# A change to a kernel

A Trainium2 kernel in Tile for eight cores. Each change is traced through the code before it is run; then its result is given, and at the end why.

## The inputs

From the reference program:

~~~python
D_MODEL = 2048
BATCH = 1
SEQ = 128
DEPTH = 1
DEC_BATCH = 1
DEC_SEQ = 256
PAST_LEN = 128
GRID_W = 64
HEAD_DIM = 128
D_MIX = D_MODEL
D_ATTN = D_MIX // 2
D_CONV = D_MIX - D_ATTN
N_HEADS = D_ATTN // HEAD_DIM
N_KV_HEADS = 2
GQA_GROUP = N_HEADS // N_KV_HEADS
D_KV = N_KV_HEADS * HEAD_DIM
CONV_WIDTH = 3
N_EXPERTS = 16
EC_CAPACITY_FACTOR = 2
D_FF_EXPERT = D_MODEL // 2
Q_BLOCK = 128
ROPE_THETA = 10000.0
RMS_EPS = 1e-6
D_IN_PROJ = D_ATTN + 2 * D_KV + 3 * D_CONV
N_MOD = 6
kernel_name = "hybrid_attn_shortconv_ec_moe_dit_step"
_drawn_inputs = setup_float32
def setup_float32(seed: int = 0) -> dict:
    key = jax.random.key(0)
    ks = jax.random.split(key, 24)
    f32 = jnp.float32
    nrm = lambda k, shape, s: jax.random.normal(k, shape, f32) * s
    d_in_s = D_MODEL ** -0.5
    return {
        "x_prompt": nrm(ks[0], (BATCH, SEQ, D_MODEL), 1.0),
        "x_sample": nrm(ks[1], (DEC_BATCH, DEC_SEQ, D_MODEL), 1.0),
        "cache_k": nrm(ks[2], (DEC_BATCH, DEPTH, PAST_LEN, N_KV_HEADS, HEAD_DIM), 1.0),
        "cache_v": nrm(ks[3], (DEC_BATCH, DEPTH, PAST_LEN, N_KV_HEADS, HEAD_DIM), 1.0),
        "c": nrm(ks[4], (DEC_BATCH, D_MODEL), 1.0),
        "c_ctx": nrm(ks[5], (D_MODEL,), 1.0),
        "w_ada": nrm(ks[6], (DEPTH, D_MODEL, N_MOD * D_MODEL), 0.5 * d_in_s),
        "b_ada": nrm(ks[7], (DEPTH, N_MOD * D_MODEL), 0.02),
        "g_norm1": 1.0 + nrm(ks[8], (DEPTH, D_MODEL), 0.02),
        "w_in": nrm(ks[9], (DEPTH, D_MODEL, D_IN_PROJ), d_in_s),
        "g_q": 1.0 + nrm(ks[10], (DEPTH, HEAD_DIM), 0.02),
        "g_k": 1.0 + nrm(ks[11], (DEPTH, HEAD_DIM), 0.02),
        "conv_w": nrm(ks[12], (DEPTH, CONV_WIDTH, D_CONV), CONV_WIDTH ** -0.5),
        "g_attn_out": 1.0 + nrm(ks[13], (DEPTH, D_ATTN), 0.02),
        "g_conv_out": 1.0 + nrm(ks[14], (DEPTH, D_CONV), 0.02),
        "w_out": nrm(ks[15], (DEPTH, D_MIX, D_MODEL), D_MIX ** -0.5),
        "g_norm2": 1.0 + nrm(ks[16], (DEPTH, D_MODEL), 0.02),
        "w_router": nrm(ks[17], (DEPTH, D_MODEL, N_EXPERTS), d_in_s),
        "w_gate": nrm(ks[18], (DEPTH, N_EXPERTS, D_MODEL, D_FF_EXPERT), d_in_s),
        "w_up": nrm(ks[19], (DEPTH, N_EXPERTS, D_MODEL, D_FF_EXPERT), d_in_s),
        "w_down": nrm(ks[20], (DEPTH, N_EXPERTS, D_FF_EXPERT, D_MODEL), D_FF_EXPERT ** -0.5),
    }
def setup_float32(seed=0):
    import zlib
    import numpy as np
    out = dict(_drawn_inputs(seed))
    spreads = {}
    factors = {'g_norm1': 2.997, 'g_q': 8.0, 'g_attn_out': 8.0, 'g_conv_out': 8.0, 'g_norm2': 8.0}
    for name, (base, spread) in spreads.items():
        noise = np.random.default_rng([zlib.crc32(name.encode()), seed]).standard_normal(out[name].shape)
        drawn = base * np.exp(spread * noise) if base else spread * noise
        out[name] = __import__('jax').numpy.asarray(drawn.astype(out[name].dtype))
    for name, factor in factors.items():
        out[name] = (out[name] * factor).astype(out[name].dtype)
    return out
def setup_inputs():
    return {k: jnp.asarray(v).astype(jnp.bfloat16) for k, v in setup_float32(0).items()}
~~~

## The kernel

This version passes the check below. Parts that the changes do not touch are left out, as marked.

~~~python
import numpy as np
import ml_dtypes
from contextlib import ExitStack
from concourse import mybir
import concourse.bass as bass
from concourse.replica_groups import get_cc_xor_peer_info
BF = mybir.dt.bfloat16
F32 = mybir.dt.float32
F16 = mybir.dt.float16
ALU = mybir.AluOpType
ACTF = mybir.ActivationFunctionType
AX = mybir.AxisListType
ALL = ("core_a", "core_b", "hbm")
GROUPS = [list(range(8))]
EPS = 1e-6
def input_shard_spec():
    return {
        "g_norm2": (None, ALL),
        "w_out": (None, None, ALL),
        "w_router": (None, ALL, None),
        "w_gate": (None, ALL, None, None),
        "w_up": (None, ALL, None, None),
        "w_down": (None, ALL, None, None),
    }
def _tables():
    bf = np.zeros((128, 128 + 32), np.float32)
    bf[:, 0:128] = np.eye(128)
    bf[:, 128:160] = np.arange(1, 33)[None, :]
    cs = np.zeros((128, 2, 256), np.float32)
    t = np.arange(256)
    inv = (10000.0 ** (-np.arange(0, 64, 2, dtype=np.float32) / 64)).astype(np.float32)
    for d in range(128):
        pos = (t // 64) if d < 64 else (t % 64)
        ang = pos.astype(np.float32) * inv[d % 32]
        cs[d, 0] = np.cos(ang)
        cs[d, 1] = np.sin(ang)
    fc = np.zeros((128, 640), np.float32)
    fc[:, 0:512] = cs.reshape(128, 512)
    for d in range(128):
        i = d % 64
        if i < 32:
            fc[d + 32, 512 + d] = -1.0
        else:
            fc[d - 32, 512 + d] = 1.0
    rl = np.zeros((8, 128, 8), np.float32)
    for r in range(8):
        rl[r, :, 0] = r < 4
        rl[r, :, 1] = r >= 4
        kv = (r // 2) if r < 4 else 0
        rl[r, :, 2] = kv == 0
        rl[r, :, 3] = kv == 1
    return bf.astype(ml_dtypes.bfloat16), fc, rl
def kernel(tc, ins, outs):
    nc = tc.nc
    V, S, G, T, D = nc.vector, nc.scalar, nc.gpsimd, nc.tensor, nc.sync
    bf_np, fc_np, rl_np = _tables()
    bf_d = nc.inline_tensor(bf_np, name="tab_bf")
    fc_d = nc.inline_tensor(fc_np, name="tab_fc")
    rl_d = nc.inline_tensor(rl_np, name="tab_rl")
    SYNC = mybir.DependencyInfo(mybir.DependencyClass.Sync, mybir.DependencyReason.DATA)
    with ExitStack() as es:
        P1 = es.enter_context(tc.sbuf_pool(name="p1", bufs=1))
        W = es.enter_context(tc.sbuf_pool(name="w", bufs=15))
        B12 = es.enter_context(tc.sbuf_pool(name="b12", bufs=2))
        PS = es.enter_context(tc.psum_pool(name="ps", bufs=2))
        def big(name):
            return PS.tile([128, 1024], F32, name=name, tag="big", bufs=2)
        def sm(name, shape=None, dt=F32):
            return PS.tile(shape or [128, 512], dt, name=name, tag="sm", bufs=4)
        def f3(name, shape=None, dt=F32):
            return P1.tile(shape or [128, 2, 384], dt, name=name, tag="f3", bufs=7)
        def k1(name, shape, dt=F32):
            return P1.tile(shape, dt, name=name, tag="k1", bufs=6)
        def o15(name, shape=None, dt=F32):
            return P1.tile(shape or [128, 384], dt, name=name, tag="o15", bufs=8)
        bulk = []
        DEPTH = 4
        def bulk_dma(out, in_):
            i = D.dma_start(out=out, in_=in_)
            if len(bulk) >= DEPTH:
                tc.add_manual_dep(i.ins, bulk[-DEPTH].ins.name, SYNC, reason="pace")
            bulk.append(i)
            return i
        S.preload_act_table_set("natural_log_exp_and_others")
        pid = D.partition_id()
        pidg = G.partition_id()
        rows = P1.tile([128, 128], BF, name="rows")
        V.memset(rows[64:128, :], 0.0)
        tb = P1.tile([128, 160], BF, name="tb")
        D.dma_start(out=rows[0:16, :], in_=ins["c_ctx"].rearrange("(k p) -> k p", p=128))
        D.dma_start(out=rows[16:32, :], in_=ins["c"].rearrange("o (k p) -> (o k) p", p=128))
        D.dma_start(out=tb[:], in_=bf_d[:])
        x_sb = B12.tile([128, 3, 2048], BF, name="x_sb", tag="b12")
        bulk_dma(x_sb[:, 0, :], ins["x_prompt"][0])
        bulk_dma(x_sb[:, 1, :], ins["x_sample"][0, 0:128, :])
        bulk_dma(x_sb[:, 2, :], ins["x_sample"][0, 128:256, :])
        for b in range(2):
            G.dma_start(
                out=rows[48 + 6 * b : 54 + 6 * b, :],
                in_=ins["b_ada"][0].rearrange("(j c) -> j c", j=6)[:, bass.ds(pidg * 256 + b * 128, 128)],
            )
        G.dma_start(out=rows[32:48, :], in_=ins["g_norm1"].rearrange("o (k p) -> (o k) p", p=128))
        G.dma_start(out=rows[60:62, :], in_=ins["g_norm2"].rearrange("o (b p) -> (o b) p", p=128))
        G.dma_start(
            out=rows[62:64, :],
            in_=ins["g_attn_out"][0, bass.ds((pidg % 4) * 256, 256)].rearrange("(b p) -> b p", p=128),
        )
        G.dma_start(
            out=rows[64:66, :],
            in_=ins["g_conv_out"][0, bass.ds((pidg % 4) * 256, 256)].rearrange("(b p) -> b p", p=128),
        )
        for b in range(2):
            G.dma_start(
                out=rows[66 + 3 * b : 69 + 3 * b, :],
                in_=ins["conv_w"][0, :, bass.ds((pidg % 4) * 256 + b * 128, 128)],
            )
        G.dma_start(out=rows[72:73, :], in_=ins["g_q"][:, :])
        G.dma_start(out=rows[73:74, :], in_=ins["g_k"][:, :])
        role = P1.tile([128, 8], F32, name="role")
        G.dma_start(out=role[:], in_=rl_d[bass.ds(pidg, 1), :, :].rearrange("o p f -> (o p) f"))
        fc = f3("fc", [128, 640])
        G.dma_start(out=fc[:], in_=fc_d[:])
        ck = P1.tile([128, 2, 128], BF, name="ck")
        G.dma_start(out=ck[:], in_=ins["cache_k"][0, 0])
        cv = P1.tile([128, 2, 128], BF, name="cv")
        G.dma_start(out=cv[:], in_=ins["cache_v"][0, 0])
        wr = P1.tile([128, 2, 16], BF, name="wr")
        G.dma_start(out=wr[:], in_=ins["w_router"][0].rearrange("(b p) e -> p b e", p=128))
        ident = tb[:, 0:128]
        iot = tb[:, 128:160]
        cs = fc[:, 0:512].rearrange("p (a b) -> p a b", a=2)
        rotT = fc[:, 512:640]
        wav = ins["w_ada"][0].rearrange("(k p) c -> p k c", p=128)
        def load_cols(src, off, name):
            t = W.tile([128, 16, 256], BF, name=name, tag="w")
            for h in range(4):
                bulk_dma(t[:, 4 * h : 4 * h + 4, :], src[:, 4 * h : 4 * h + 4, bass.ds(off, 256)])
            return t
        wa = {}
        for j in (0, 1):
            wa[j] = load_cols(wav, pid * 256 + j * 2048, f"wa{j}")
        winv = ins["w_in"][0].rearrange("(k p) c -> p k c", p=128)
        role_r = pid // 4
        offs = [
            pid * 256 + role_r * 512,
            role_r * (pid + 2) * 256 + 1024,
            role_r * (pid + 5) * 256 + 1280,
        ]
        wi = [None] * 3
        for s in (1, 0, 2):
            wi[s] = load_cols(winv, offs[s], f"wi{s}")
        x_own = o15("x_own", [128, 3, 256], BF)
        D.dma_start(out=x_own[:, 0, :], in_=ins["x_prompt"][0, :, bass.ds(pid * 256, 256)])
        D.dma_start(
            out=x_own[:, 1:3, :],
            in_=ins["x_sample"][0, :, bass.ds(pid * 256, 256)].rearrange("(t p) c -> p t c", p=128),
        )
        for j in (3, 4, 2):
            wa[j] = load_cols(wav, pid * 256 + j * 2048, f"wa{j}")
        wo = W.tile([128, 16, 256], BF, name="wo", tag="w")
        wov = ins["w_out"][0].rearrange("(k p) c -> p k c", p=128)
        for h in range(4):
            bulk_dma(wo[:, 4 * h : 4 * h + 4, :], wov[:, 4 * h : 4 * h + 4, :])
        wa[5] = load_cols(wav, pid * 256 + 5 * 2048, "wa5")
        wg, wu, wd = {}, {}, {}
        for e in range(2):
            for nm, dst, src in (("g", wg, ins["w_gate"]), ("u", wu, ins["w_up"])):
                v = src[0, e].rearrange("(k p) f -> p k f", p=128)
                for c in range(4):
                    t = W.tile([128, 4, 1024], BF, name=f"w{nm}{e}{c}", tag="w")
# ... lines 171 to 173 left out
        for q in (3, 2, 1, 0):
            for e in range(2):
                wd[e, q] = W.tile([128, 8, 512], BF, name=f"wd{e}{q}", tag="w")
            v = [ins["w_down"][0, e].rearrange("(k p) f -> p k f", p=128) for e in range(2)]
            if q >= 2:
                for e in range(2):
                    for h in range(4):
                        bulk_dma(wd[e, q][:, 2 * h : 2 * h + 2, :], v[e][:, 2 * h : 2 * h + 2, q * 512 : q * 512 + 512])
            else:
                for a in (256, 0):
                    for e in range(2):
# ... lines 185 to 189 left out
        with tc.manual_schedule(engines={T.engine}):
            ones = P1.tile([128, 512], BF, name="ones")
            V.memset(ones[:], 1.0)
            onesf = P1.tile([128, 256], F32, name="onesf")
            V.memset(onesf[:], 1.0)
            epsc = P1.tile([128, 1], F32, name="epsc")
            V.memset(epsc[:], EPS)
            SC = 128 ** -0.5
            lsc = P1.tile([128, 1], F32, name="lsc")
            V.memset(lsc[:], float(np.log(SC)))
            ident16 = P1.tile([128, 128], F16, name="ident16")
            V.tensor_copy(ident16[:], ident)
            identf = P1.tile([128, 128], F32, name="identf")
            V.tensor_copy(identf[:], ident)
            affp = P1.tile([128, 2, 64], F32, name="affp")
            V.memset(affp[:], -1.0)
            hx = []
            for e in range(2):
                h_ = P1.tile([128, 8, 64], BF, name=f"hx{e}")
                V.memset(h_[:], 0.0)
                hx.append(h_)
            ss2 = P1.tile([128, 4], F32, name="ss2")
            V.memset(ss2[:], 0.0)
            def rstd_of(out, in_, n, bias=0.0):
                S.activation(out, in_, ACTF.Ln, bias=epsc[:], scale=1.0 / n)
                S.activation(out, out, ACTF.Exp, scale=-0.5, bias=bias)
            def warm(n):
                ps = sm("warm")
                for i in range(n):
                    T.matmul(ps[:], lhsT=ones[:, 0:128], rhs=ones[:], start=True, stop=True)
            ctp = sm("ctp", [128, 128], BF)
            T.transpose(ctp[:, 0:32], rows[0:32, :], ident[0:32, 0:32])
            cnd = P1.tile([128, 2, 16], F32, name="cnd")
            cndf = cnd[:].rearrange("p a b -> p (a b)")
            V.tensor_copy(cndf, ctp[:, 0:32])
            sg = P1.tile([128, 32], F32, name="sg")
# ... lines 226 to 228 left out
            silT = P1.tile([128, 16, 2], F16, name="silT")
            V.tensor_mul(silT[:].rearrange("p k c -> p c k"), cnd[:], sg[:].rearrange("p (c k) -> p c k", c=2))
            def mod_cols(js, name):
# ... lines 232 to 245 left out
                sb = P1.tile([128, m, 2, 2], F32, name=name)
# ... lines 247 to 253 left out
            ss1 = P1.tile([128, 2, 3], F32, name="ss1")
            r1 = P1.tile([128, 3], F32, name="r1")
            xT = B12.tile([128, 16, 384], F16, name="xT", tag="b12")
            for t in range(3):
# ... lines 258 to 269 left out
                rd = P1.tile([128, 128], F16, name="rd", tag="rd", bufs=2)
# ... lines 271 to 289 left out
            cols = P1.tile([128, 128], F32, name="cols")
# ... lines 291 to 300 left out
            mods = P1.tile([128, 8, 8], F32, name="mods")
            with tc.collective(replica_groups=GROUPS, shared_outs=[mods[:]], sems=1, stream="e1") as cc:
                inc = cc.remote_dma_broadcast_einops(
                    mods[:], mod1[:].rearrange("p m b c -> p (m b c)"), remote_sem=cc.sems[0], repeat="R p f -> S p R f"
                )
                cc.wait_inc(cc.sems[0], inc, acquire=[mods[:]])
            warm(6)
            modv = mods[:].rearrange("p r (m b c) -> p r m b c", m=2, b=2)
            A1 = P1.tile([128, 8, 2, 2], F32, name="A1")
# ... lines 310 to 318 left out
            hT = B12.tile([128, 16, 384], F16, name="hT", tag="b12")
# ... lines 320 to 328 left out
                        last_h = (V if e == "V" else G).tensor_scalar(hT[:, k, sl], xT[:, k, sl], sc_, sh_, ALU.mult, ALU.add)
# ... lines 330 to 333 left out
            def proj_start():
                ps = big("pj")
                return ps[:].rearrange("p (b n) -> p b n", b=2)
            def proj_blk(pv, s, b):
                for k in range(16):
                    T.matmul(
                        pv[:, b, 0:384],
                        lhsT=wi[s][:, k, b * 128 : b * 128 + 128],
                        rhs=hT[:, k, :],
                        start=(k == 0),
                        stop=(k == 15),
                    )
            def norm_sq(sqin, nm):
                sq = o15(nm + "sq", [128, 384], BF)
                S.activation(sq[:], sqin, ACTF.Square)
                return sq
            def norm_rope(src, sq, f, nm, bias):
                ssp = sm("ssp")
                T.matmul(ssp[:, 0:384], lhsT=ones[:, 0:128], rhs=sq[:], start=True, stop=True)
                rp = sm("rp")
                T.matmul(rp[:, 0:256], lhsT=rotT, rhs=src[:, 128:384], start=True, stop=True)
                rs = o15(nm + "rs")
                rstd_of(rs[:], ssp[:, 0:384], 128, bias)
                rt = o15(nm + "rt", [128, 256])
                G.tensor_tensor(src[:, 128:384], src[:, 128:384], cs[:, 0], ALU.mult)
                V.tensor_tensor(rt[:], rp[:, 0:256], cs[:, 1], ALU.mult)
                V.tensor_tensor(src[:, 128:384], src[:, 128:384], rt[:], ALU.add)
                V.tensor_tensor(f, src[:], rs[:], ALU.mult)
# ... lines 362 to 369 left out
            kpr = P1.tile([128, 2, 128], F32, name="kpr")
# ... lines 371 to 376 left out
            kf = P1.tile([128, 384], F16, name="kf")
# ... lines 378 to 380 left out
            def q_blk(b):
                u = o15(f"qu{b}")
                sq = norm_sq(pq[:, b, 0:384], f"q{b}")
                V.tensor_scalar_mul(u[:], pq[:, b, 0:384], gqc)
                S.activation(qraw[:, b, :], pq[:, b, 0:384], ACTF.Copy, scale=role[:, 1:2])
                return u, sq
# ... lines 387 to 396 left out
            with tc.issue_after(last_v.ins):
                def pick(out, a, b_, shape, nm):
                    tmp = P1.tile(shape, F32, name=nm, tag="pk", bufs=4)
                    V.tensor_scalar_mul(tmp[:], a, m0)
                    V.scalar_tensor_tensor(out, b_, m1, tmp[:], ALU.mult, ALU.add)
                vsel = P1.tile([128, 4, 128], BF, name="vsel")
                pick(vsel[:, 3, :], cv[:, 0, :], cv[:, 1, :], [128, 128], "vtmp2")
                kcs = P1.tile([128, 128], BF, name="kcs")
# ... lines 405 to 407 left out
                kc = P1.tile([128, 128], BF, name="kc")
# ... lines 409 to 413 left out
            mx = P1.tile([128, 6], F32, name="mx")
            sme = P1.tile([128, 6], F32, name="sme")
# ... lines 416 to 443 left out
            vout = P1.tile([128, 2, 128], BF, name="vout")
# ... lines 445 to 461 left out
            with tc.issue_after(last_v.ins):
                gsel = P1.tile([128, 2], F32, name="gsel")
                V.tensor_scalar_mul(gsel[:], gat, role[:, 0:1])
                V.scalar_tensor_tensor(gsel[:], gcv, role[:, 1:2], gsel[:], ALU.mult, ALU.add)
            def send_mix(h):
                with tc.collective(replica_groups=GROUPS, shared_outs=[mixa[:, h]], sems=1, stream=f"e2{h}") as cc:
                    inc = cc.remote_dma_broadcast_einops(
                        mixa[:, h], mixs[:, h, :], remote_sem=cc.sems[0], repeat="R p f -> S p R f"
                    )
                    cc.wait_inc(cc.sems[0], inc, acquire=[mixa[:, h]])
            mraw = f3("mraw")
            mixs = o15("mixs", [128, 2, 384], BF)
            msq = o15("msq", [128, 2, 384], BF)
            mixa = B12.tile([128, 2, 8, 384], BF, name="mixa", tag="b12")
            for h in range(2):
                pts = P1.tile([128, 4, 256], F16, name=f"pt{h}", tag="pt", bufs=2)
# ... lines 478 to 507 left out
            ssa = P1.tile([128, 8, 4], F32, name="ssa")
            with tc.collective(replica_groups=GROUPS, shared_outs=[ssa[:]], sems=1, stream="e2s") as cc:
                inc = cc.remote_dma_broadcast_einops(ssa[:], ss2[:], remote_sem=cc.sems[0], repeat="R p f -> S p R f")
                cc.wait_inc(cc.sems[0], inc, acquire=[ssa[:]])
            send_mix(1)
            mod2 = mod_cols((3, 4), "mod2")
            g1c = mod_cols((2,), "g1c")
            Gc = P1.tile([128, 2, 2], F32, name="Gc")
# ... lines 516 to 518 left out
            wrf = P1.tile([128, 2, 16], F32, name="wrf")
# ... lines 520 to 525 left out
            wrG = P1.tile([128, 2, 2, 16], F32, name="wrG")
# ... lines 527 to 529 left out
            s3 = P1.tile([128, 83], F32, name="s3")
            sa = P1.tile([128, 2, 3], F32, name="sa")
# ... lines 532 to 534 left out
            ra = P1.tile([128, 2, 3], F32, name="ra")
# ... lines 536 to 538 left out
            def wout(b, g, h):
                for r in range(4 * g, 4 * g + 4):
                    T.matmul(
                        pw[b][g][:, 0:384],
                        lhsT=wo[:, 2 * r + h, b * 128 : b * 128 + 128],
                        rhs=mixa[:, h, r, :],
                        start=(h == 0 and r % 4 == 0),
                        stop=(h == 1 and r % 4 == 3),
                    )
# ... lines 548 to 577 left out
            oh = B12.tile([128, 3, 16, 64], F16, name="oh", tag="b12")
# ... lines 579 to 590 left out
            s3a = P1.tile([128, 51], F32, name="s3a")
# ... lines 592 to 615 left out
            with tc.collective(replica_groups=GROUPS, shared_outs=[r3[:]], sems=1, stream="e3") as cc:
                inc = cc.remote_dma_broadcast_einops(r3[:], s3[:], remote_sem=cc.sems[0], repeat="R p f -> S p R f")
                cc.wait_inc(cc.sems[0], inc, acquire=[r3[:]])
            g2c = mod_cols((5,), "g2c")
            x1 = P1.tile([128, 3, 256], F32, name="x1")
# ... lines 621 to 625 left out
            l3 = P1.tile([128, 83], F32, name="l3")
# ... lines 627 to 629 left out
            r2 = P1.tile([128, 3], F32, name="r2")
            rstd_of(r2[:], l3v[:, :, 16], 2048)
            x1n = o15("x1n", [128, 3, 256], F16)
            aff = P1.tile([128, 3, 16], F32, name="aff")
# ... lines 634 to 638 left out
            am = P1.tile([128, 3], F32, name="am")
# ... lines 640 to 658 left out
            m8 = P1.tile([64, 4, 8], F32, name="m8")
# ... lines 660 to 670 left out
            V.tensor_scalar(msk[:], wk[1][:], -2.0, None, ALU.is_equal)
            V.tensor_tensor_scan(wk[0][:], onesf[0:64, :], msk[:], 0.0, ALU.mult, ALU.add)
            V.tensor_tensor(wk[0][:], wk[0][:], msk[:], ALU.mult)
            warm(12)
            slp = sm("slp")
            for i in range(2):
                T.transpose(slp[:, i * 64 : i * 64 + 64], wk[0][:, i * 128 : i * 128 + 128], identf[0:64, 0:64])
            rk = P1.tile([128, 3, 16], BF, name="rk")
            V.tensor_copy(rk[:, 0:2, :], slp[:, 0:64].rearrange("p (a e) -> p a e", a=2)[:, :, 0:16])
            V.tensor_copy(rk[:, 2, :], slp[:, 96:112])
            for t in (1, 2, 0):
                n = 16 if t == 0 else 32
                o = 32 if t == 0 else 0
                V.tensor_tensor(
                    oh[:, t, :, o : o + n],
                    rk[:, t, :].unsqueeze(2).to_broadcast([128, 16, n]),
                    iot[:, 0:n].unsqueeze(1).to_broadcast([128, 16, n]),
                    ALU.is_equal,
                )
            xs = f3("xs", [128, 8, 2, 2, 48], F16)
            for b in range(2):
                xp = big("xp")
                for t in (1, 2):
                    T.matmul(
# ... lines 695 to 700 left out
                T.matmul(
                    xp[:, 512:768], lhsT=x1n[:, 0, b * 128 : b * 128 + 128], rhs=oh[:, 0, :, 32:48], start=True, stop=True
                )
                o32 = xs[:, :, b, :, 0:32]
# ... lines 705 to 707 left out
                if b == 0:
                    V.tensor_scalar(o32, i32, Gc[:, b, 1:2], mod2[:, 0, b, 1:2], ALU.mult, ALU.add)
                    V.tensor_scalar(o16, i16, Gc[:, b, 0:1], mod2[:, 0, b, 0:1], ALU.mult, ALU.add)
                else:
                    S.activation(o32, i32, ACTF.Identity, bias=mod2[:, 0, b, 1:2], scale=Gc[:, b, 1:2])
                    S.activation(o16, i16, ACTF.Identity, bias=mod2[:, 0, b, 0:1], scale=Gc[:, b, 0:1])
            xr = f3("xr", [128, 8, 2, 2, 48], F16)
            with tc.collective(replica_groups=GROUPS, shared_outs=[xr[:]], sems=1, stream="e5") as cc:
                inc = cc.remote_dma_broadcast_einops(
                    xr[:].rearrange("p r b e n -> p r (b e n)"),
                    xs[:].rearrange("p s b e n -> p s (b e n)"),
                    remote_sem=cc.sems[0],
                    rearrange="R p S f -> S p R f",
                )
                cc.wait_inc(cc.sems[0], inc, acquire=[xr[:]])
            stys = B12.tile([128, 6144], BF, name="stys", tag="b12")
            affv = [affp[:, 0, 0:16], affp[:, 0, 32:48], affp[:, 1, 32:48]]
            st = stys[:, 0:3072].bitcast(F16).rearrange("p (r n) -> p r n", r=8)
            for t in range(3):
                V.tensor_tensor(oh[:, t], oh[:, t], affv[t].unsqueeze(2).to_broadcast([128, 16, 64]), ALU.mult)
                tp = sm("stp", [128, 8, 128], F16)
                for r in range(8):
                    T.transpose(tp[:, r, :], oh[:, t, 2 * r : 2 * r + 2, :].rearrange("p e s -> p (e s)"), ident16[:])
                S.copy(st[:, :, t * 128 : t * 128 + 128], tp[:])
            ys = stys[:, 3072:5120]
            for e in range(2):
                pgu = big("pgu")
                res = [pgu[:, 0:512], pgu[:, 512:1024]]
                for ps, w in zip(res, (wg, wu)):
                    first = True
                    for c in range(4):
                        for kk in range(4):
                            k = 4 * c + kk
                            for f in range(8):
                                T.matmul(
                                    ps[:, f * 48 : f * 48 + 48],
                                    lhsT=w[e, c][:, kk, f * 128 : f * 128 + 128],
                                    rhs=xr[:, k // 2, k % 2, e, :],
                                    start=first,
                                    stop=(k == 15),
                                    skip_group_check=True,
                                )
                                first = False
                sgm = o15("sgm")
                S.activation(sgm[:], res[0][:, 0:384], ACTF.Exp, scale=-1.0)
                V.tensor_scalar_add(sgm[:], sgm[:], 1.0)
                V.reciprocal(sgm[:], sgm[:])
                V.tensor_tensor(sgm[:], sgm[:], res[0][:, 0:384], ALU.mult)
                V.tensor_tensor(
                    hx[e][:, :, 0:48],
                    sgm[:].rearrange("p (f n) -> p f n", f=8),
                    res[1][:, 0:384].rearrange("p (f n) -> p f n", f=8),
                    ALU.mult,
                )
            sqp = o15("sqp", [128, 2, 128], BF)
            S.activation(sqp[:], kpr[:], ACTF.Square)
            spp = sm("spp")
            T.matmul(spp[:, 0:256], lhsT=ones[:, 0:128], rhs=sqp[:].rearrange("p b n -> p (b n)"), start=True, stop=True)
            rsp = o15("rsp", [128, 2, 128])
            rstd_of(rsp[:].rearrange("p b n -> p (b n)"), spp[:, 0:256], 128)
            kn = o15("kn", [128, 2, 128])
            for b in range(2):
                V.scalar_tensor_tensor(kn[:, b, :], kpr[:, b, :], gkc, rsp[:, b, :], ALU.mult, ALU.mult)
            kp = sm("kp")
            for b in range(2):
                T.transpose(kp[:, b * 128 : b * 128 + 128], kn[:, b, :], identf[:])
            kout = P1.tile([128, 2, 128], BF, name="kout")
            V.tensor_copy(kout[:].rearrange("p b n -> p (b n)"), kp[:, 0:256])
            D.dma_start(out=outs[2][0, 0], in_=kout[:])
            D.dma_start(out=outs[3][0, 0], in_=vout[:])
            g2b = P1.tile([128, 2, 256], F32, name="g2b", tag="pt", bufs=2)
            gps = sm("gps")
            for c in range(2):
                for b in range(2):
                    dg = P1.tile([128, 128], F32, name="dg2", tag="pk", bufs=4)
                    V.tensor_scalar_mul(dg[:], identf[:], g2c[:, 0, b, c : c + 1])
                    T.matmul(
                        gps[:, c * 256 + b * 128 : c * 256 + b * 128 + 128],
                        lhsT=onesf[:, 0:128],
                        rhs=dg[:],
                        start=True,
                        stop=True,
                    )
            S.copy(g2b[:].rearrange("p c n -> p (c n)"), gps[:])
            ev = B12.tile([128, 8, 3, 256], BF, name="ev", tag="b12")
            G.memset(ev[:], 0.0)
            evb = f3("evb", [128, 2, 3, 256], BF)
            G.memset(evb[:], 0.0)
            yra = W.tile([128, 8, 256], BF, name="yra", tag="w")
            yrb = W.tile([128, 8, 256], BF, name="yrb", tag="w")
            G.memset(yrb[:], 0.0)
            ysb = o15("ysb", [128, 768], BF)
            G.memset(ys[:, 0:768], 0.0)
            def down(dst, q, a, w):
                for e in range(2):
                    for f in range(8):
                        T.matmul(
                            dst[e * 64 : e * 64 + 64, 0:w],
                            lhsT=hx[e][:, f, :],
                            rhs=wd[e, q][:, f, a : a + w],
                            start=(f == 0),
                            stop=(f == 7),
                            skip_group_check=True,
                        )
            def evac(dst, src, w):
                V.tensor_copy(dst[:, 0 : w // 2], src[:, 0 : w // 2])
                S.copy(dst[:, w // 2 : w], src[:, w // 2 : w])
            def combine(yr, name):
                fn = o15(name, [128, 3, 256], BF)
                for t in range(3):
                    cp = sm("cp")
                    for r in range(8):
                        T.matmul(
                            cp[:, 0:256],
                            lhsT=st[:, r, t * 128 : t * 128 + 128],
                            rhs=yr[:, r, :],
                            start=(r == 0),
                            stop=(r == 7),
                        )
                    tmp = k1("ftmp", [128, 256])
                    V.tensor_tensor(tmp[:], cp[:, 0:256], g2b[:, 0 if t == 0 else 1, :], ALU.mult)
                    V.tensor_tensor(fn[:, t, :], tmp[:], x1[:, t, :], ALU.add)
                return fn
            for q in (3, 2):
                yp = sm(f"yp{q}")
                down(yp[:], q, 0, 512)
                evac(ys[:, q * 512 : q * 512 + 512], yp[:], 512)
            yb = [big("ypb0"), big("ypb1")]
            down(yb[1][:, 0:512], 1, 256, 256)
            evac(ys[:, 768:1024], yb[1][:, 0:256], 256)
            with tc.collective(replica_groups=GROUPS, shared_outs=[yra[:]], sems=1, stream="e6") as cc:
                inc = cc.remote_dma_broadcast_einops(
                    yra[:],
                    ys[:].rearrange("p (s c) -> p s c", s=8),
                    remote_sem=cc.sems[0],
                    rearrange="R p S f -> S p R f",
                )
                cc.wait_inc(cc.sems[0], inc, acquire=[yra[:]])
            down(yb[1][:, 512:1024], 1, 0, 256)
            evac(ysb[:, 512:768], yb[1][:, 512:768], 256)
            down(yb[0][:, 0:512], 0, 256, 256)
            evac(ysb[:, 256:512], yb[0][:, 0:256], 256)
            fina = combine(yra, "fina")
            down(yb[0][:, 512:1024], 0, 0, 256)
            evac(ysb[:, 0:256], yb[0][:, 512:768], 256)
            with tc.collective(
                replica_groups=GROUPS, shared_outs=[yrb[:], ev[:], evb[:]], sems=3, stream="e7"
            ) as cc:
                sb, sa_, se = cc.sems
                def peers(arm):
                    r = arm.logical % 8
                    base = arm.logical - r
                    def info(src, dst):
                        return get_cc_xor_peer_info(base + src, src ^ dst, node_id_4=arm.node_id_4)
                    def send(out, in_, sem, dst):
                        p = info(r, dst)
                        cc.remote_dma(
                            out,
                            in_,
                            remote_sem=sem,
                            pid=p.peer_pid,
                            routing_id=p.peer_routing_id,
                            dma_engine_mask=p.peer_dma_mask,
                        )
                    def total(srcs, dst):
                        return sum(bin(info(i, dst).peer_dma_mask).count("1") for i in srcs)
                    return r, send, total
                for arm in tc.SwitchCoreId([mybir.EngineType.Pool]):
                    r, send, total = peers(arm)
                    for d in (2, 1):
                        send(yrb[:, r, :], ysb[:, d * 256 : d * 256 + 256], sb, d)
                    if r >= 3:
                        send(ev[:, r], fina[:], sa_, 0)
                    send(yrb[:, r, :], ysb[:, 0:256], sb, 0)
                    if r == 0:
                        cc.wait_inc(sa_, total(range(3, 8), 0), acquire=[ev[:]])
                    if r < 3:
                        cc.wait_inc(sb, total(range(8), r), acquire=[yrb[:]])
                finb = combine(yrb, "finb")
                for arm in tc.SwitchCoreId([mybir.EngineType.Pool]):
                    r, send, total = peers(arm)
                    if r in (1, 2):
                        send(evb[:, r - 1], finb[:], se, 0)
                    if r == 0:
                        cc.wait_inc(se, total((1, 2), 0), acquire=[evb[:]])
            dst = [outs[0][0], outs[1][0, 0:128, :], outs[1][0, 128:256, :]]
            for t in range(3):
                D.dma_start(out=dst[t][:, 768:2048], in_=ev[:, 3:8, t, :])
            for t in range(3):
                S.dma_start(out=dst[t][:, 0:256], in_=finb[:, t, :])
            for t in range(3):
                D.dma_start(out=dst[t][:, 256:768], in_=evb[:, :, t, :])
~~~

## The check

Each version is built for the chip and then run in the instruction-level simulator with its race detector on. The run must end, and the outputs must be finite and agree with the reference within bounds. A version can fail by a data race, a semaphore race, a deadlock, NaN or inf, wrong values, a read of memory that it has not written, or a refusal by the build. The simulator fills memory that was never written with NaN and refuses most reads of bytes that still belong to an earlier tile. Tile gives a tile its slot at its first write; tiles of one tag take their slots in the order in which the code first writes them, while other ready work may be reordered; a deadlock over slots is found when the kernel is built. The race detector takes semaphore waits and drains, with what follows from them, as order. Queue order serves between TensorE's matmuls and transposes, except in the row-tile case below; on another engine it does not order a compute instruction's write after an earlier compute instruction's read, whatever the distance. It also counts as data races, when nothing orders them, two engines on one PSUM bank and 32-partition quadrant, reads included; two matmuls from different row tiles of one tiling mode into one bank and quadrant; and two Pool instructions in which different Q7 cores both read or both write the same 16 partitions, the cores being counted from each operand's start partition. A wait on an engine's compute instruction covers its earlier compute instructions. Most reads of SBUF or PSUM bytes last written under another tensor's name are refused, padding included.

## Change 1, to the kernel above

~~~diff
--- before.py
+++ after.py
@@ -23,25 +23,21 @@
         "w_down": (None, ALL, None, None),
     }
 def _tables():
-    bf = np.zeros((128, 128 + 32), np.float32)
+    bf = np.zeros((128, 288), np.float32)
     bf[:, 0:128] = np.eye(128)
     bf[:, 128:160] = np.arange(1, 33)[None, :]
-    cs = np.zeros((128, 2, 256), np.float32)
-    t = np.arange(256)
+    for d in range(128):
+        if d % 64 < 32:
+            bf[d + 32, 160 + d] = -1.0
+        else:
+            bf[d - 32, 160 + d] = 1.0
+    fc = np.zeros((128, 2, 64), np.float32)
+    t = np.arange(64)
     inv = (10000.0 ** (-np.arange(0, 64, 2, dtype=np.float32) / 64)).astype(np.float32)
     for d in range(128):
-        pos = (t // 64) if d < 64 else (t % 64)
-        ang = pos.astype(np.float32) * inv[d % 32]
-        cs[d, 0] = np.cos(ang)
-        cs[d, 1] = np.sin(ang)
-    fc = np.zeros((128, 640), np.float32)
-    fc[:, 0:512] = cs.reshape(128, 512)
-    for d in range(128):
-        i = d % 64
-        if i < 32:
-            fc[d + 32, 512 + d] = -1.0
-        else:
-            fc[d - 32, 512 + d] = 1.0
+        ang = t.astype(np.float32) * inv[d % 32]
+        fc[d, 0] = np.cos(ang)
+        fc[d, 1] = np.sin(ang)
     rl = np.zeros((8, 128, 8), np.float32)
     for r in range(8):
         rl[r, :, 0] = r < 4
@@ -49,7 +45,7 @@
         kv = (r // 2) if r < 4 else 0
         rl[r, :, 2] = kv == 0
         rl[r, :, 3] = kv == 1
-    return bf.astype(ml_dtypes.bfloat16), fc, rl
+    return bf.astype(ml_dtypes.bfloat16), fc.reshape(128, 128), rl
 def kernel(tc, ins, outs):
     nc = tc.nc
     V, S, G, T, D = nc.vector, nc.scalar, nc.gpsimd, nc.tensor, nc.sync
@@ -86,7 +82,7 @@
         pidg = G.partition_id()
         rows = P1.tile([128, 128], BF, name="rows")
         V.memset(rows[64:128, :], 0.0)
-        tb = P1.tile([128, 160], BF, name="tb")
+        tb = P1.tile([128, 288], BF, name="tb")
         D.dma_start(out=rows[0:16, :], in_=ins["c_ctx"].rearrange("(k p) -> k p", p=128))
         D.dma_start(out=rows[16:32, :], in_=ins["c"].rearrange("o (k p) -> (o k) p", p=128))
         D.dma_start(out=tb[:], in_=bf_d[:])
@@ -118,8 +114,9 @@
         G.dma_start(out=rows[73:74, :], in_=ins["g_k"][:, :])
         role = P1.tile([128, 8], F32, name="role")
         G.dma_start(out=role[:], in_=rl_d[bass.ds(pidg, 1), :, :].rearrange("o p f -> (o p) f"))
+        fcc = o15("fcc", [128, 2, 64])
+        G.dma_start(out=fcc[:].rearrange("p a b -> p (a b)"), in_=fc_d[:])
         fc = f3("fc", [128, 640])
-        G.dma_start(out=fc[:], in_=fc_d[:])
         ck = P1.tile([128, 2, 128], BF, name="ck")
         G.dma_start(out=ck[:], in_=ins["cache_k"][0, 0])
         cv = P1.tile([128, 2, 128], BF, name="cv")
@@ -130,6 +127,10 @@
         iot = tb[:, 128:160]
         cs = fc[:, 0:512].rearrange("p (a b) -> p a b", a=2)
         rotT = fc[:, 512:640]
+        cs4 = fc[:, 0:512].rearrange("p (a i j) -> p a i j", a=2, i=4)
+        for lo, src in ((0, fcc[0:64, :, 0:4].unsqueeze(3)), (64, fcc[64:128].unsqueeze(2))):
+            G.tensor_copy(cs4[lo : lo + 64], src.to_broadcast([64, 2, 4, 64]))
+        G.tensor_copy(rotT, tb[:, 160:288])
         wav = ins["w_ada"][0].rearrange("(k p) c -> p k c", p=128)
         def load_cols(src, off, name):
             t = W.tile([128, 16, 256], BF, name=name, tag="w")
@@ -150,11 +151,7 @@
         for s in (1, 0, 2):
             wi[s] = load_cols(winv, offs[s], f"wi{s}")
         x_own = o15("x_own", [128, 3, 256], BF)
-        D.dma_start(out=x_own[:, 0, :], in_=ins["x_prompt"][0, :, bass.ds(pid * 256, 256)])
-        D.dma_start(
-            out=x_own[:, 1:3, :],
-            in_=ins["x_sample"][0, :, bass.ds(pid * 256, 256)].rearrange("(t p) c -> p t c", p=128),
-        )
+        G.tensor_copy(x_own[:], x_sb[:, :, bass.ds(pidg * 256, 256)])
         for j in (3, 4, 2):
             wa[j] = load_cols(wav, pid * 256 + j * 2048, f"wa{j}")
         wo = W.tile([128, 16, 256], BF, name="wo", tag="w")
@@ -731,16 +728,15 @@
                 S.copy(st[:, :, t * 128 : t * 128 + 128], tp[:])
             ys = stys[:, 3072:5120]
             for e in range(2):
-                pgu = big("pgu")
-                res = [pgu[:, 0:512], pgu[:, 512:1024]]
-                for ps, w in zip(res, (wg, wu)):
+                res = [sm(f"pgu{i}") for i in range(2)]
+                for i, w in enumerate((wg, wu)):
                     first = True
                     for c in range(4):
                         for kk in range(4):
                             k = 4 * c + kk
                             for f in range(8):
                                 T.matmul(
-                                    ps[:, f * 48 : f * 48 + 48],
+                                    res[i][:, f * 48 : f * 48 + 48],
                                     lhsT=w[e, c][:, kk, f * 128 : f * 128 + 128],
                                     rhs=xr[:, k // 2, k % 2, e, :],
                                     start=first,
@@ -748,47 +744,18 @@
                                     skip_group_check=True,
                                 )
                                 first = False
-                sgm = o15("sgm")
-                S.activation(sgm[:], res[0][:, 0:384], ACTF.Exp, scale=-1.0)
-                V.tensor_scalar_add(sgm[:], sgm[:], 1.0)
-                V.reciprocal(sgm[:], sgm[:])
-                V.tensor_tensor(sgm[:], sgm[:], res[0][:, 0:384], ALU.mult)
+                    if i == 0:
+                        sgm = o15("sgm")
+                        S.activation(sgm[:], res[0][:, 0:384], ACTF.Exp, scale=-1.0)
+                        V.tensor_scalar_add(sgm[:], sgm[:], 1.0)
+                        V.reciprocal(sgm[:], sgm[:])
+                        V.tensor_tensor(sgm[:], sgm[:], res[0][:, 0:384], ALU.mult)
                 V.tensor_tensor(
                     hx[e][:, :, 0:48],
                     sgm[:].rearrange("p (f n) -> p f n", f=8),
                     res[1][:, 0:384].rearrange("p (f n) -> p f n", f=8),
                     ALU.mult,
                 )
-            sqp = o15("sqp", [128, 2, 128], BF)
-            S.activation(sqp[:], kpr[:], ACTF.Square)
-            spp = sm("spp")
-            T.matmul(spp[:, 0:256], lhsT=ones[:, 0:128], rhs=sqp[:].rearrange("p b n -> p (b n)"), start=True, stop=True)
-            rsp = o15("rsp", [128, 2, 128])
-            rstd_of(rsp[:].rearrange("p b n -> p (b n)"), spp[:, 0:256], 128)
-            kn = o15("kn", [128, 2, 128])
-            for b in range(2):
-                V.scalar_tensor_tensor(kn[:, b, :], kpr[:, b, :], gkc, rsp[:, b, :], ALU.mult, ALU.mult)
-            kp = sm("kp")
-            for b in range(2):
-                T.transpose(kp[:, b * 128 : b * 128 + 128], kn[:, b, :], identf[:])
-            kout = P1.tile([128, 2, 128], BF, name="kout")
-            V.tensor_copy(kout[:].rearrange("p b n -> p (b n)"), kp[:, 0:256])
-            D.dma_start(out=outs[2][0, 0], in_=kout[:])
-            D.dma_start(out=outs[3][0, 0], in_=vout[:])
-            g2b = P1.tile([128, 2, 256], F32, name="g2b", tag="pt", bufs=2)
-            gps = sm("gps")
-            for c in range(2):
-                for b in range(2):
-                    dg = P1.tile([128, 128], F32, name="dg2", tag="pk", bufs=4)
-                    V.tensor_scalar_mul(dg[:], identf[:], g2c[:, 0, b, c : c + 1])
-                    T.matmul(
-                        gps[:, c * 256 + b * 128 : c * 256 + b * 128 + 128],
-                        lhsT=onesf[:, 0:128],
-                        rhs=dg[:],
-                        start=True,
-                        stop=True,
-                    )
-            S.copy(g2b[:].rearrange("p c n -> p (c n)"), gps[:])
             ev = B12.tile([128, 8, 3, 256], BF, name="ev", tag="b12")
             G.memset(ev[:], 0.0)
             evb = f3("evb", [128, 2, 3, 256], BF)
@@ -796,8 +763,8 @@
             yra = W.tile([128, 8, 256], BF, name="yra", tag="w")
             yrb = W.tile([128, 8, 256], BF, name="yrb", tag="w")
             G.memset(yrb[:], 0.0)
+            G.memset(yra[:], 0.0)
             ysb = o15("ysb", [128, 768], BF)
-            G.memset(ys[:, 0:768], 0.0)
             def down(dst, q, a, w):
                 for e in range(2):
                     for f in range(8):
@@ -828,32 +795,44 @@
                     V.tensor_tensor(tmp[:], cp[:, 0:256], g2b[:, 0 if t == 0 else 1, :], ALU.mult)
                     V.tensor_tensor(fn[:, t, :], tmp[:], x1[:, t, :], ALU.add)
                 return fn
-            for q in (3, 2):
-                yp = sm(f"yp{q}")
-                down(yp[:], q, 0, 512)
-                evac(ys[:, q * 512 : q * 512 + 512], yp[:], 512)
+            ya = [sm("yp3"), sm("yp2")]
             yb = [big("ypb0"), big("ypb1")]
-            down(yb[1][:, 0:512], 1, 256, 256)
-            evac(ys[:, 768:1024], yb[1][:, 0:256], 256)
-            with tc.collective(replica_groups=GROUPS, shared_outs=[yra[:]], sems=1, stream="e6") as cc:
-                inc = cc.remote_dma_broadcast_einops(
-                    yra[:],
-                    ys[:].rearrange("p (s c) -> p s c", s=8),
-                    remote_sem=cc.sems[0],
-                    rearrange="R p S f -> S p R f",
-                )
-                cc.wait_inc(cc.sems[0], inc, acquire=[yra[:]])
-            down(yb[1][:, 512:1024], 1, 0, 256)
-            evac(ysb[:, 512:768], yb[1][:, 512:768], 256)
-            down(yb[0][:, 0:512], 0, 256, 256)
-            evac(ysb[:, 256:512], yb[0][:, 0:256], 256)
-            fina = combine(yra, "fina")
-            down(yb[0][:, 512:1024], 0, 0, 256)
-            evac(ysb[:, 0:256], yb[0][:, 512:768], 256)
+            down(ya[0][:], 3, 0, 512)
+            evac(ys[:, 1536:2048], ya[0][:], 512)
+            sqp = o15("sqp", [128, 2, 128], BF)
+            S.activation(sqp[:], kpr[:], ACTF.Square)
+            spp = sm("spp")
+            T.matmul(spp[:, 0:256], lhsT=ones[:, 0:128], rhs=sqp[:].rearrange("p b n -> p (b n)"), start=True, stop=True)
+            rsp = o15("rsp", [128, 2, 128])
+            rstd_of(rsp[:].rearrange("p b n -> p (b n)"), spp[:, 0:256], 128)
+            kn = o15("kn", [128, 2, 128])
+            for b in range(2):
+                V.scalar_tensor_tensor(kn[:, b, :], kpr[:, b, :], gkc, rsp[:, b, :], ALU.mult, ALU.mult)
+            kp = sm("kp")
+            for b in range(2):
+                T.transpose(kp[:, b * 128 : b * 128 + 128], kn[:, b, :], identf[:])
+            kout = k1("kout", [128, 2, 128], BF)
+            V.tensor_copy(kout[:].rearrange("p b n -> p (b n)"), kp[:, 0:256])
+            g2b = P1.tile([128, 2, 256], F32, name="g2b", tag="pt", bufs=2)
+            gps = sm("gps")
+            for c in range(2):
+                for b in range(2):
+                    dg = P1.tile([128, 128], F32, name="dg2", tag="pk", bufs=4)
+                    V.tensor_scalar_mul(dg[:], identf[:], g2c[:, 0, b, c : c + 1])
+                    T.matmul(
+                        gps[:, c * 256 + b * 128 : c * 256 + b * 128 + 128],
+                        lhsT=onesf[:, 0:128],
+                        rhs=dg[:],
+                        start=True,
+                        stop=True,
+                    )
+            S.copy(g2b[:].rearrange("p c n -> p (c n)"), gps[:])
+            down(ya[1][:], 2, 0, 512)
+            evac(ys[:, 1024:1536], ya[1][:], 512)
             with tc.collective(
-                replica_groups=GROUPS, shared_outs=[yrb[:], ev[:], evb[:]], sems=3, stream="e7"
+                replica_groups=GROUPS, shared_outs=[yra[:], yrb[:], ev[:], evb[:]], sems=4, stream="e6"
             ) as cc:
-                sb, sa_, se = cc.sems
+                sya, syb, sea, seb = cc.sems
                 def peers(arm):
                     r = arm.logical % 8
                     base = arm.logical - r
@@ -872,24 +851,44 @@
                     def total(srcs, dst):
                         return sum(bin(info(i, dst).peer_dma_mask).count("1") for i in srcs)
                     return r, send, total
+                down(yb[1][:, 0:512], 1, 256, 256)
+                evac(ys[:, 768:1024], yb[1][:, 0:256], 256)
+                warm(3)
                 for arm in tc.SwitchCoreId([mybir.EngineType.Pool]):
                     r, send, total = peers(arm)
-                    for d in (2, 1):
-                        send(yrb[:, r, :], ysb[:, d * 256 : d * 256 + 256], sb, d)
+                    for d in (7, 6, 5, 4, 3):
+                        send(yra[:, r, :], ys[:, d * 256 : d * 256 + 256], sya, d)
                     if r >= 3:
-                        send(ev[:, r], fina[:], sa_, 0)
-                    send(yrb[:, r, :], ysb[:, 0:256], sb, 0)
+                        cc.wait_inc(sya, total(range(8), r), acquire=[yra[:]])
+                down(yb[1][:, 512:1024], 1, 0, 256)
+                evac(ysb[:, 512:768], yb[1][:, 512:768], 256)
+                warm(3)
+                fina = combine(yra, "fina")
+                down(yb[0][:, 0:512], 0, 256, 256)
+                evac(ysb[:, 256:512], yb[0][:, 0:256], 256)
+                down(yb[0][:, 512:1024], 0, 0, 256)
+                evac(ysb[:, 0:256], yb[0][:, 512:768], 256)
+                D.dma_start(out=outs[2][0, 0], in_=kout[:])
+                D.dma_start(out=outs[3][0, 0], in_=vout[:])
+                warm(8)
+                for arm in tc.SwitchCoreId([mybir.EngineType.Pool]):
+                    r, send, total = peers(arm)
+                    send(yrb[:, r, :], ysb[:, 512:768], syb, 2)
+                    if r >= 3:
+                        send(ev[:, r], fina[:], sea, 0)
+                    for d in (1, 0):
+                        send(yrb[:, r, :], ysb[:, d * 256 : d * 256 + 256], syb, d)
                     if r == 0:
-                        cc.wait_inc(sa_, total(range(3, 8), 0), acquire=[ev[:]])
+                        cc.wait_inc(sea, total(range(3, 8), 0), acquire=[ev[:]])
                     if r < 3:
-                        cc.wait_inc(sb, total(range(8), r), acquire=[yrb[:]])
+                        cc.wait_inc(syb, total(range(8), r), acquire=[yrb[:]])
                 finb = combine(yrb, "finb")
                 for arm in tc.SwitchCoreId([mybir.EngineType.Pool]):
                     r, send, total = peers(arm)
                     if r in (1, 2):
-                        send(evb[:, r - 1], finb[:], se, 0)
+                        send(evb[:, r - 1], finb[:], seb, 0)
                     if r == 0:
-                        cc.wait_inc(se, total((1, 2), 0), acquire=[evb[:]])
+                        cc.wait_inc(seb, total((1, 2), 0), acquire=[evb[:]])
             dst = [outs[0][0], outs[1][0, 0:128, :], outs[1][0, 128:256, :]]
             for t in range(3):
                 D.dma_start(out=dst[t][:, 768:2048], in_=ev[:, 3:8, t, :])
~~~

### Trace

**Step 1. Hunks in order.**
- `_tables`: `bf` is 288 columns, with the rotation matrix in 160:288. `fc` becomes [128,2,64], returned as (128,128).
- `tb` grows to 288 columns, 256 bytes more per partition.
- `fcc` is a new tile in tag `o15` (8 slots), loaded from `fc_d`. `fc` (tag `f3`) is no longer loaded by DMA.
- Three Pool copies fill `fc`: `cs4[0:64]`, `cs4[64:128]` and `rotT`.
- `x_own` comes from a Pool copy of `x_sb` instead of two DMAs.
- Gate and up sums use two `sm` tiles instead of one `big`. The silu part moves between the two matmul groups.
- The K output block and `g2b` move behind `down` of q=3. `kout` goes to tag `k1`.
- `yra` is memset; the memset of `ys[:, 0:768]` goes.
- Streams e6 and e7 merge into one collective with semaphores `sya, syb, sea, seb`; the sends are rewritten; `warm` calls are added.

**Step 2. Are the table values the same?**
The old table had `pos = t // 64` for d<64 and `t % 64` otherwise, with t = 64i+j. The new `cs4` is [p, a, i, j].
- For d<64, `fcc[0:64, :, 0:4].unsqueeze(3)` is [64,2,4,1] and yields the entry for position i. At t=0 this is i=0, at t=130 i=2, at t=255 i=3.
- For d≥64, `fcc[64:128].unsqueeze(2)` is [64,2,1,64] and yields j: 0, 2 and 63 for the same t.

The angles use the same float32 product. The rotation has the same rows and signs, and -1, 0 and 1 are exact in bf16. Columns 0:512 and 512:640 cover all of `fc`. The values are equal.

**Step 3. Are the new Pool operands legal?**
All are in SBUF. The copies cast bf16 to fp32 or keep their dtype. `x_sb[:, :, bass.ds(pidg * 256, 256)]` uses the Pool engine's own id, and its last start is 1792, ending at 2048. The three column blocks are x_prompt and the two halves of x_sample, matching the old `x_own[:, 0]` and `x_own[:, 1:3]`. `x_sb` is read before `hT` can take a `b12` slot, since the slot's release depends on all its readers. Legal, and the content is right.

**Step 4. Which Q7 cores do these copies use?**
With cores counted from each operand's start partition:
- copy lo=0: partitions 0-63, cores 0-3.
- copy lo=64: `cs4[64:128]` and `fcc[64:128]` start at 64, so core 0 has 64-79, core 1 has 80-95, core 2 has 96-111, core 3 has 112-127.
- `G.tensor_copy(rotT, tb[:, 160:288])`: starts at 0, so core 4 has 64-79, and so on to core 7 on 112-127.

Copies lo=0 and lo=64 share no partitions. Copy lo=64 and the `rotT` copy do: on 64-79, core 0 reads and writes in one, core 4 reads and writes in the other. That is the pair the check counts as a race, unless something orders it.

**Step 5. Does something order the pair?**
Copy lo=64 reads `fcc` and writes `fc` columns 0:512. The `rotT` copy reads `tb` and writes `fc` columns 512:640. No byte is shared, so no data dependency follows. The `rotT` copy needs only the `tb` load, made by DMA from `D`; that wait says nothing of a Pool instruction. Queue order does not help: the Trainium skill's GPSIMD page says consecutive Pool instructions are no barrier between Q7 cores, and that a core starts the next one as soon as its own share is done. The `x_own` copy is in the same position: start partition 0, all 128 partitions, input `x_sb`, output another tile. Whether the builder adds a wait for such pairs on its own is not shown. No printed line closes this.

**Step 6. Slots of `o15`, `k1`, `w` and space.**
`fcc` takes 512 bytes of a 1536-byte slot and is dead after two copies. `tb` adds 256 bytes and `kout` gives 512 back by joining `k1`, where it fits the 1024 bytes of `ftmp`. `ysb` is still first written after `kn`, as `evac(ysb[:, 512:768]...)` follows the K block.

Tag `w` holds 34 tiles before `yrb`: 10 for wa, wi and wo, 16 for gate and up, 8 for down. `yrb` and then `yra` need the 20th and 21st released. Both are expert 1's gate or up weights, read by matmuls that wait on neither memset. No slot cycle is seen.

**Step 7. PSUM.**
`big` has two 2-bank slots and `sm` four banks, 8 in all. In the gate loop `pgu0` and `pgu1` are separate banks, so the `Exp` read of `pgu0` does not meet TensorE writing `pgu1`. Each bank's first matmul has `start=first`; at f=1 the bits of its columns are clear and the matmul overwrites, as the PSUM page states. The first writes then run `yp3`, `spp`, `kp`, `gps`, `yp2`, each freed by its copy or activation. `ya` is named early but takes its slots at those writes.

**Step 8. Are the sent bytes written?**
The first round sends `ys[:, d * 256 : ...]` for d = 7..3, columns 768:2048. The evacuations fill 1536:2048, 1024:1536 and 768:1024. Columns 0:768 are no longer sent, so the dropped memset is harmless. `ysb` 512:768, 256:512 and 0:256 are all evacuated before the second round. Ranks 0-2 get no `yra` data, but `combine(yra)` there reads the new memset's zeros.

**Step 9. Semaphores and cycles.**
Each core sends to ranks 3-7 on `sya`, itself included. Ranks ≥3 wait for `total(range(8), r)`: all eight senders. Sends come before the wait, so no circle forms. `syb` receives eight senders at ranks 0-2, `sea` ranks 3-7 at rank 0, `seb` ranks 1 and 2. Each wait is for the full sum of its own semaphore, and no two purposes share one. `fina` is computed after the `sya` wait and before its send.

**Step 10. Weighing.**
The arithmetic, slots, PSUM and exchange close. What stays open is step 5: copy lo=64 uses cores 0-3 on partitions 64-127, and the `rotT` copy uses cores 4-7 there, with no shared byte to make a wait. It is reached early, before any matmul. Only an automatic wait of the builder would remove it. The forecast is a data race between these Pool copies, with a pass as the alternative.

Verdict before the run: it fails with a data race (chance of passing: 40 in 100).

### Result

The version passed the check.

## Why change 1 passed

A near version was refused by the build:

~~~text
ValueError: Not enough space for pool "b12" with 24 kb per partition, max_allocated=0 in MemoryType.SB. There was 23.46875 kb per partition left
Pool allocated at kernel.py:68
~~~

From that version to this one:

~~~diff
--- before.py
+++ after.py
@@ -115,5 +115,5 @@
         role = P1.tile([128, 8], F32, name="role")
         G.dma_start(out=role[:], in_=rl_d[bass.ds(pidg, 1), :, :].rearrange("o p f -> (o p) f"))
-        fcc = P1.tile([128, 2, 64], F32, name="fcc")
+        fcc = o15("fcc", [128, 2, 64])
         G.dma_start(out=fcc[:].rearrange("p a b -> p (a b)"), in_=fc_d[:])
         fc = f3("fc", [128, 640])
@@ -812,5 +812,5 @@
             for b in range(2):
                 T.transpose(kp[:, b * 128 : b * 128 + 128], kn[:, b, :], identf[:])
-            kout = P1.tile([128, 2, 128], BF, name="kout")
+            kout = k1("kout", [128, 2, 128], BF)
             V.tensor_copy(kout[:].rearrange("p b n -> p (b n)"), kp[:, 0:256])
             g2b = P1.tile([128, 2, 256], F32, name="g2b", tag="pt", bufs=2)
~~~

The tightest place is SBUF space, and the builder's message decides it. In the near version `b12` needs 24 KiB, two slots of 3·2048·2 = 12288 bytes, or 24576 bytes. Only 23.46875 KiB, 24032 bytes, were left, so 544 were missing. That version gave `fcc` (2·64·4 = 512 bytes) and `kout` (2·128·2 = 512 bytes) their own places.

`fcc = o15("fcc", [128, 2, 64])` and `kout = k1("kout", [128, 2, 128], BF)` put both into existing slots, at least 1536 and 1024 bytes by the printed shapes. That frees 1024 bytes: 25056 left, 480 to spare. Either move alone would leave 24544, 32 short (not run). Against the earlier passing kernel, `tb` costs 256 bytes and `kout` returns 512, so the total shrinks.

The exchange holds too. `cc.wait_inc` only announces a count. `combine(yra, "fina")` stands after the join and waits for the largest total over the arms, and ranks 0 to 2 read the zeros of `G.memset(yra[:], 0.0)`. Each purpose has its own semaphore.

The copy into `cs4[64:128]` and the `rotT` copy put different Q7 cores on partitions 64 to 127. The detector reported nothing. What orders or exempts that pair is not visible in the printed lines.

On a chip. No chip run of this version is shown, and a pass in the simulator leaves that open.

The trace in hindsight. The forecast was wrong. The weighing in step 10 went wrong. Step 5 found no shared byte, wrote "no data dependency follows", and left open whether the builder adds a wait between the copies. Step 10 then forecast the race as if no wait were there, which was never shown. Both copies write one tile, `fc`, Pool is not under `tc.manual_schedule(engines={T.engine})`, and the builder places the waits and may reorder Pool work. The core map in step 4 is right and the hazard real, but an unproved absence of order carried the verdict; the passing version has the same lines.

Step 6 had the right space figures, 256 added and 512 returned, but drew no total from them: the sum falls below that of a kernel known to fit, which closes the risk that the build runs out of SBUF space.

Step 9 treated `cc.wait_inc` as a wait in program order after the sends. It executes nothing; the later reads of `yra`, `yrb`, `ev` and `evb` wait. Step 7's list of `sm` writes omits the `warm` and `cp` tiles, which hold a bank only until their last matmul or read.

To carry over. When a change adds a small tile to a nearly full SBUF, net its bytes against the passing kernel and check whether it has its own place or shares a tag whose slot is already large enough. A Pool core-map hazard makes a race forecast only as strong as the evidence that no wait lies between the two instructions.
